# A change to a kernel

A Trainium2 kernel in Tile. Each change is traced through the code before it is run; then its result is given, and at the end why.

## The inputs

From the reference program:

~~~python
D_MODEL = 1024
BATCH = 1
SEQ = 512
DEPTH = 2
HEAD_DIM = 64
N_HEADS_A = D_MODEL // (2 * HEAD_DIM)
N_HEADS_B = D_MODEL // (2 * HEAD_DIM)
N_KV_B = N_HEADS_B // 4
N_HEADS_C = D_MODEL // HEAD_DIM
WINDOW_B = 128
DILATION_PAIRS = ((128, 1), (512, 4), (2048, 16))
BLOCK = 128
D_FF = 4 * D_MODEL
EPS = 1e-6
EVEN_IN_WIDTH = 3 * N_HEADS_A * HEAD_DIM + N_HEADS_B * HEAD_DIM + 2 * N_KV_B * HEAD_DIM
EVEN_MIX_WIDTH = (N_HEADS_A + N_HEADS_B) * HEAD_DIM
ODD_IN_WIDTH = 3 * N_HEADS_C * HEAD_DIM + N_HEADS_C
ODD_MIX_WIDTH = N_HEADS_C * HEAD_DIM
kernel_name = "hybrid_dilated_swa_sink_fox_sqrelu"
_drawn_inputs = setup_inputs
def setup_inputs(seed: int = 0) -> dict:
    key = jax.random.key(seed)
    ks = jax.random.split(key, 18)
    n_even = (DEPTH + 1) // 2
    n_odd = DEPTH // 2
    d = D_MODEL
    def nrm(k, shape, fan_in):
        return jax.random.normal(k, shape, jnp.float32) * fan_in ** -0.5
    def gain(k, shape):
        return 1.0 + 0.02 * jax.random.normal(k, shape, jnp.float32)
    return {
        "x": jax.random.normal(ks[0], (BATCH, SEQ, d), jnp.float32),
        "g_mix": gain(ks[1], (DEPTH, d)),
        "g_mlp": gain(ks[2], (DEPTH, d)),
        "w_in_even": nrm(ks[3], (n_even, d, EVEN_IN_WIDTH), d),
        "a_q_gain": gain(ks[4], (n_even, HEAD_DIM)),
        "a_k_gain": gain(ks[5], (n_even, HEAD_DIM)),
        "b_q_gain": gain(ks[6], (n_even, HEAD_DIM)),
        "b_k_gain": gain(ks[7], (n_even, HEAD_DIM)),
        "b_sinks": 0.5 * jax.random.normal(ks[8], (n_even, N_HEADS_B), jnp.float32),
        "w_out_even": nrm(ks[9], (n_even, EVEN_MIX_WIDTH, d), EVEN_MIX_WIDTH),
        "w_in_odd": nrm(ks[10], (n_odd, d, ODD_IN_WIDTH), d),
        "b_forget": jax.random.uniform(ks[11], (n_odd, N_HEADS_C), jnp.float32, 2.0, 6.0),
        "c_q_gain": gain(ks[12], (n_odd, HEAD_DIM)),
        "c_k_gain": gain(ks[13], (n_odd, HEAD_DIM)),
        "w_out_odd": nrm(ks[14], (n_odd, ODD_MIX_WIDTH, d), ODD_MIX_WIDTH),
        "w_up": nrm(ks[15], (DEPTH, d, D_FF), d),
        "w_down": nrm(ks[16], (DEPTH, D_FF, d), D_FF),
    }
def setup_inputs(seed=0):
    import zlib
    import numpy as np
    out = dict(_drawn_inputs(seed))
    spreads = {}
    factors = {'g_mix': 4.632,
     'a_q_gain': 8.0,
     'a_k_gain': 8.0,
     'b_q_gain': 8.0,
     'b_k_gain': 8.0,
     'c_q_gain': 8.0,
     'c_k_gain': 8.0,
     'b_sinks': 64.0}
    for name, (base, spread) in spreads.items():
        noise = np.random.default_rng([zlib.crc32(name.encode()), seed]).standard_normal(out[name].shape)
        drawn = base * np.exp(spread * noise) if base else spread * noise
        out[name] = __import__('jax').numpy.asarray(drawn.astype(out[name].dtype))
    for name, factor in factors.items():
        out[name] = (out[name] * factor).astype(out[name].dtype)
    return out
~~~

## The kernel

This version passes the check below. Parts that the changes do not touch are left out, as marked.

~~~python
# ... lines 1 to 4 stand in the diff
from concourse import mybir
from concourse.masks import make_identity
F32 = mybir.dt.float32
F32R = mybir.dt.float32r
BF16 = mybir.dt.bfloat16
I32 = mybir.dt.int32
AF = mybir.ActivationFunctionType
OP = mybir.AluOpType
AX = mybir.AxisListType
PSUM = bass.MemoryType.PSUM
P = 128
S = 512
D = 1024
DC = D // P
NT = S // P
FF = 4096
HD = 64
EPS = 1e-6
BIG = 1e30
HA = 8
HC = 16
RAW = 4
NHI = 7
NLO = 7
PAT_OP = (('pool', 'pool'), ('pool', 'dve'), ('pool', 'dve'), ('act', 'pool'))
SQ = (4, 4, 5, 5, 6, 6, 7, 7, 10)
R = 6
PAT_START = (('act', 'dve'), ('act', 'dve'))
WARM = 24
# ... lines 34 to 39 stand in the diff
XL = ((0, 0, 256), (0, 256, 512), (1, 0, 512), (1, 0, 0))
SQP = 5
SENG_W = 'vvvv'
FIN15 = (0, 0, 1, 3, 5)
REST = 11
UNP = True
LD1 = 6
PRE0 = 3
LS = 2
FIN = (0, 0, 1, 1, 2)
FIND = (0, 3, 7, 12, 17)
SCALE = (12, 14, 16, 18)
FIN12 = (0, 5)
RPL = 22
SC3 = (1, 3, 5, 7)
STATS = 3
# ... lines 56 to 62 stand in the diff
YLO = 'dve'
SSQ = "vector"
def trunk(ctx, tc, x, g_mix, g_mlp, w_in_even, a_q_gain, a_k_gain, b_q_gain, b_k_gain, b_sinks,
          w_out_even, w_in_odd, b_forget, c_q_gain, c_k_gain, w_out_odd, w_up, w_down, out):
    nc = tc.nc
    slopes = (2.0 ** (-8.0 * np.arange(1, 17) / 16)).astype(np.float32)
    consts = ctx.enter_context(tc.tile_pool(name="consts", bufs=1))
    small = ctx.enter_context(tc.tile_pool(name="small", bufs=2))
    act = ctx.enter_context(tc.tile_pool(name="act", bufs=14))
    wp = ctx.enter_context(tc.tile_pool(name="wp", bufs=3))
    ps = ctx.enter_context(tc.tile_pool(name="ps", bufs=1, space=PSUM))
    dram = ctx.enter_context(tc.tile_pool(name="dram", bufs=1, space=bass.MemoryType.DRAM))
    def bank(tag, name):
        return ps.tile([P, 512], F32, tag=tag, bufs=BANKS[tag], name=name)
    def slot(name):
        return act.tile([P, 2, 512], F32R, tag="act", name=name)
    def acc_slot(name):
        return act.tile([P, 2, 512], F32, tag="acc", bufs=4, name=name)
    ident = consts.tile([P, P], F32, name="ident")
    make_identity(nc, ident)
    identb = consts.tile([P, P], BF16, name="identb")
    nc.vector.tensor_copy(identb, ident)
    ones = consts.tile([P, P], F32, name="ones")
    nc.vector.memset(ones, 1.0)
    warm = consts.tile([P, 1], F32, name="warm")
    nc.scalar.activation(warm, ones[:, :1], AF.Exp)
    gcol = consts.tile([P, 40], F32, name="gcol")
    gg = consts.tile([P, 3], F32, name="gg")
    nsink = consts.tile([P, HA], F32, name="nsink")
    bfor = consts.tile([P, HC], F32, name="bfor")
    maskb = consts.tile([P, P], BF16, name="maskb")
    nc.gpsimd.memset(maskb, 0.0)
    nc.gpsimd.affine_select(out=maskb, in_=maskb, pattern=[[-1, P]], compare_op=OP.is_ge, fill=-BIG,
                            base=0, channel_multiplier=1)
    xsp = dram.tile([DC // 2, P, 2, 512], F32, name="xsp")
# ... lines 98 to 103 stand in the diff
        y, t1 = (small.tile([P, NT * 8], F32, tag=f"rsq{i}", name="rsq")[:, :NT * n]
                 .rearrange("p (t h) -> p t h", h=n) for i in range(2))
        b = small.tile([P, NT * 8], I32, tag="rsqb", name="rsqb")[:, :NT * n].rearrange("p (t h) -> p t h", h=n)
        nc.vector.tensor_scalar(b, v.bitcast(I32), 1, None, op0=OP.logical_shift_right)
        nc.vector.tensor_scalar(y.bitcast(I32), b, -1.0, float(0x5f3759df), op0=OP.mult, op1=OP.add)
        for k in range(3):
            nc.vector.scalar_tensor_tensor(t1, v, -0.5, y, op0=OP.mult, op1=OP.mult)
            nc.vector.tensor_mul(t1, t1, y)
            nc.vector.scalar_tensor_tensor(dst if k == 2 else y, t1, 1.5, y, op0=OP.add, op1=OP.mult)
    def col_stats(ms):
        v = small.tile([P, NT], F32, tag="msv", name="msv")
        nc.vector.tensor_scalar(v, ms, 1.0 / D, EPS, op0=OP.mult, op1=OP.add)
        nc.vector.tensor_scalar_mul(ecol, v, EPS)
        rsqrt_small(rcol.unsqueeze(2), v.unsqueeze(2))
    def in_order(m):
        if cnt["start"]:
            tc.keep_in_program_order(m)
    def split(dst_h, dst_l, src, eng, lo="dve"):
        if eng == "act":
            in_order(nc.scalar.copy(dst_h, src))
        elif eng == "pool":
            nc.gpsimd.tensor_scalar(dst_h, src, 1.0, 1.0, op0=OP.mult, op1=OP.mult)
        else:
            nc.vector.tensor_copy(dst_h, src)
        in_order((nc.gpsimd if lo == "pool" else nc.vector).tensor_sub(dst_l, src, dst_h.bitcast(F32)))
    def scale_split(dst_h, dst_l, src, g):
        in_order(nc.scalar.activation(dst_h, src, AF.Copy, scale=g))
        in_order(nc.vector.scalar_tensor_tensor(dst_l, src, g, dst_h.bitcast(F32), op0=OP.mult, op1=OP.subtract))
    def mm3(o, wh, wl, xh, xl, start, stop, pin=False, more=False):
        m = nc.tensor.matmul(o, wh, xh, start=start, stop=False, skip_group_check=more)
        if pin:
            tc.keep_in_program_order(m)
        nc.tensor.matmul(o, wl, xh, start=False, stop=False, skip_group_check=more)
        nc.tensor.matmul(o, wh, xl, start=False, stop=stop, skip_group_check=more)
    def parts(src, eng):
# ... lines 139 to 144 left out
        raw = wp.tile([P, kw, w], F32, tag="wraw", bufs=RAW, name="wraw")
# ... lines 146 to 155 left out
    def layer_attention(li, hT, w_in, w_out, stats=None):
        with ExitStack() as c2:
            ap = c2.enter_context(tc.tile_pool(name=f"att{li}", bufs=1, reuse_waits="tile"))
            if li == 0:
                dist = ap.tile([P, 512], mybir.dt.float16, tag="dist", name="dist")
                lt = ap.tile([P, 512], F32, tag="lt", name="lt")
                lb = ap.tile([P, 256], BF16, tag="lb", name="lb")
            vset = [ap.tile([P, NT, 4, P], F32R, tag=f"v{i}", name=f"v{i}") for i in range(2)]
            p3 = ap.tile([P, 2, 512], F32R, tag="PT3", name="PT3")
            nc.gpsimd.memset(p3[:, :, 256:384].bitcast(F32), 0.0)
            def project(cols, use, pat=PAT_ATT, ahead=False):
                n = sum(b - a for a, b in cols)
                outs = [bank("pA", f"pj{t}") for t in range(NT)]
                pairs = 0
                kw = 4 if n == 256 else 2
                w = 1024 // kw if n <= 512 and n in (256, 512) else n
                for k0 in range(0, DC, kw):
                    srcs, o = [], 0
                    for a, b in cols:
                        srcs.append((0, o, w_in[k0 * P:(k0 + kw) * P, a:b]))
                        o += b - a
                    ws = load_w(srcs, w, kw, pat)
                    if ahead:
                        yield 0
                    last = k0 + kw == DC
                    for m in range(NT if last else kw):
                        for k, t in ([(k0 + kk, m) for kk in range(kw)] if last else [(k0 + m, t) for t in range(NT)]):
                            kk = k - k0
                            o = outs[t][:, :n]
                            ts = slice(t * P, (t + 1) * P)
                            xh, xl = hT[k][:, 0, ts], hT[k][:, 1, ts]
                            hi, lo = ws[kk]
                            nc.tensor.matmul(o, xh, hi[:, :n], start=k == 0, stop=False)
                            nc.tensor.matmul(o, xh, lo[:, :n], start=False, stop=False)
                            nc.tensor.matmul(o, xl, hi[:, :n], start=False, stop=k == DC - 1)
                            pairs += 1
                            if pairs % GRAIN == 0:
# ... lines 193 to 225 stand in the diff
                for h in range(2):
                    r = slice(h * HD, (h + 1) * HD)
                    r2 = slice((1 - h) * HD, (2 - h) * HD)
# ... lines 229 to 237 stand in the diff
                    k = ap.tile([P, 2, 512], F32R, tag="K", bufs=3, name="K")
                    r = slice(h * HD, (h + 1) * HD)
                    for r2 in (r, slice((1 - h) * HD, (2 - h) * HD)):
                        nc.sync.dma_start(k[r2].bitcast(F32), both[r].bitcast(F32))
                    ks.append(k)
                return ks
            def prep_v(outs, off, nh, i):
                V = vset[i % 2]
                for t in range(NT):
                    src = outs[t][:, off:off + nh * HD].rearrange("p (h d) -> p h d", d=HD)
                    scale_split(V[:, t, :nh, :HD], V[:, t, :nh, HD:], src, rcol[:, t:t + 1])
                return V
            def scores(q, k, j, kind, h, pr):
                bias = ap.tile([P, 512], F32, tag="bias", bufs=2, name="bias")
                if kind == "a":
                    nc.vector.scalar_tensor_tensor(bias, dist, -8.0 * float(slopes[HA + h]), lt, op0=OP.mult, op1=OP.add)
                elif kind == "b":
                    nc.vector.scalar_tensor_tensor(bias[:, :256], dist[:, 256:], -8.0 * float(slopes[h]), lb,
                                                   op0=OP.mult, op1=OP.add)
                else:
                    nc.sync.dma_start(bias, csp[h:h + 1, :].to_broadcast([P, S]))
                negm = small.tile([P, NT], F32, tag="negm", name="negm")
                den = small.tile([P, NT], F32, tag="den", name="den")
                rden = small.tile([P, NT], F32, tag="rden", name="rden")
                ps_ = []
                for i in range(NT):
                    qs = q[:, j, i * P:(i + 1) * P]
                    s = bank("pB", "S")
                    if kind == "b":
                        k0 = max(i - 1, 0) * P
                        n, nv = 256, (P if i == 0 else 256)
                    else:
                        k0 = 0
                        nv = (i + 1) * P
                        n = max(nv, 256)
                    nc.tensor.matmul(s[:, :n], qs, k[:, 0, k0:k0 + n], start=True, stop=False)
                    nc.tensor.matmul(s[:, :n], qs, k[:, 1, k0:k0 + n], start=False, stop=kind != "c")
# ... lines 275 to 277 left out
                    elif kind == "a":
# ... lines 279 to 281 left out
                    p = ap.tile([P, (i + 1) * P + (4 if i < 2 else 0)], F32, tag=f"P{i}", bufs=2, name="P")
# ... lines 283 to 286 left out
                    nc.vector.tensor_tensor_reduce(
                        out=p[:, :nv], in0=s[:, :nv], in1=b, op0=OP.add, op1=OP.min, scale=-0.125,
# ... lines 289 to 291 left out
                    pr.append(p)
                    ps_.append(p[:, :nv])
                    if i >= 2:
                        i0 = 0 if i == 2 else 3
                        nc.vector.reciprocal(rden[:, i0:i + 1], den[:, i0:i + 1])
                        for n in range(i0, i + 1):
                            if PSC[n] == "a":
                                nc.scalar.activation(ps_[n], ps_[n], AF.Copy, scale=rden[:, n:n + 1])
                            else:
                                nc.gpsimd.tensor_scalar(ps_[n], ps_[n], rden[:, n:n + 1], 1.0, op0=OP.mult, op1=OP.mult)
                    yield
            def values(pr, kind, V, vs, yf, j):
                pts = []
                for c in range(NT):
                    pt = bank("pB", "PT")
                    blocks = [i for i in range(c, NT) if kind != "b" or i <= c + 1]
                    n = len(blocks) * P
                    for i in blocks:
                        kb = c - (max(i - 1, 0) if kind == "b" else 0)
                        nc.tensor.transpose(pt[:, (i - c) * P:(i - c + 1) * P],
                                            pr[i][:, kb * P:(kb + 1) * P], ident)
# ... lines 313 to 316 left out
                    elif c == 2:
# ... lines 318 to 322 left out
                    nc.scalar.copy(dst[:, 0], pt[:, :n])
                    nc.vector.tensor_sub(dst[:, 1], pt[:, :n], dst[:, 0].bitcast(F32))
                    pts.append((rhs, cols))
                    yield
                po = bank("pB", "O")
                for n_, c in enumerate((0, 2, 1, 3) if kind == "b" else (0, 1, 2, 3)):
                    rhs, cols = pts[c]
                    for part in range(2):
                        nc.tensor.matmul(po[:, cols], V[:, c, vs], rhs[:, part], start=n_ == 0 and part == 0,
                                         stop=n_ == 3 and part == 1, skip_group_check=True)
                r = slice(j * HD, (j + 1) * HD)
                nc.scalar.copy(yf[r], po[HD:])
                nc.vector.tensor_add(yf[r], po[:HD], yf[r])
                yield
            ys = [None] * 8
            def head_values(prev):
                if prev is None:
                    return
                pr, kind, V, vs, yf, j, n = prev
                yield from values(pr, kind, V, vs, yf, j)
                if j:
                    y = slot(f"y{li}_{n}")
                    ys[n] = y
                    split(y[:, 0], y[:, 1], yf, "act", YLO)
            last_head = [None]
            pair = []
            def attend(get, koff, V, vslot, kind, h0, np_, y0, then=None):
                for p_ in range(np_):
                    q, kk = pair.pop(0) if pair else get(p_)
                    yf = ap.tile([P, 512], F32, tag="yf", bufs=1, name="yf")
                    yield
                    for j in range(2):
                        h = h0 + 2 * p_ + j
                        pr = []
                        old = head_values(last_head[0])
# ... lines 358 to 366 stand in the diff
                            yield
                        last_head[0] = (pr, kind, V(), vslot(2 * p_ + j), yf, j, y0 + p_)
            def last_values():
                for _ in head_values(last_head[0]):
                    yield
                last_head[0] = None
            def chain(*gens):
                for g in gens:
                    yield from g
            def run(att, dense, points):
                a = d = 0
# ... lines 378 to 389 stand in the diff
                if dense is not None:
                    for _ in dense:
                        pass
            accs = []
            def out_weights(pairs, c0):
                np_ = len(pairs)
                w = 1024 // np_
                runs, k = [], 0
                while k < np_:
                    m = k
                    while m + 1 < np_ and pairs[m + 1] == pairs[m] + 1:
                        m += 1
                    runs.append((k, 0, w_out[pairs[k] * P:(pairs[m] + 1) * P, c0 * P:c0 * P + w]))
                    k = m + 1
                return load_w(runs, w, np_, PAT_OP)
            def out_part(pairs, first, finish=None, tiles=None):
# ... lines 406 to 411 stand in the diff
                        tiles[c0] = out_weights(pairs, c0)
                    ws = tiles[c0]
                    cw = slice(e * P, (e + 1) * P)
                    if first and c % 2 == 0:
                        xl = wp.tile([P, 2, 512], F32, tag="wraw", bufs=RAW, name="xl")
                        nc.sync.dma_start(xl, xsp[c // 2])
                        accs.append(acc_slot(f"acc{li}_{c // 2}"))
                    o = bank("pA", "op")
                    for kk, n in enumerate(pairs):
                        mm3(o, ws[kk][0][:, cw], ws[kk][1][:, cw], ys[n][:, 0], ys[n][:, 1], kk == 0, kk == np_ - 1)
                    a = accs[c // 2][:, c % 2]
# ... lines 423 to 429 stand in the diff
                def use(outs):
                    st["v", g] = prep_v(outs, 0, 4, i)
                return use
            def qk_use(key, nh, *sq):
                def use(outs):
                    st["qk", key] = norm_heads(outs, nh, *sq)
                return use
            def all_of(gen):
                for _ in gen:
                    pass
            if li == 0:
                def qk_a(g):
                    return project([(g * 256, g * 256 + 256), (512 + g * 256, 512 + g * 256 + 256)], qk_use(g, 8),
                                   *((PAT_START, True) if g == 0 else ()))
                def v_a(g):
# ... lines 445 to 451 stand in the diff
                    def use(outs):
                        st["v", 3] = prep_v(outs, P, 2, 1)
                        st["k", "b"] = norm_heads(outs, 2)
                    return project([(2048, 2304)], use, PAT_START)
                def get_b(p_):
                    if p_ == 0:
                        st["kb"] = prep_k(st["k", "b"], 0, gg[:, 1:2])
                    k = st["kb"][p_ // 2]
                    return prep_q(st["qk", "b"], p_ * P), [k, k]
                def att_b(then):
                    return attend(get_b, 0, lambda: st["v", 3], lambda j: j // 4, "b", 0, 4, 4, then)
                tables, first, qk0 = make_tables(ap, dist, lt, lb), start(ap, hT), qk_a(0)
                next(tables)
                for i, n in enumerate((1, 1 + 8 // GRAIN, 1 + 8 // GRAIN, 1 + 8 // GRAIN)):
                    cnt["start"] = i < STARTPIN
                    next(first)
                    for _ in range(n):
                        next(qk0)
                    if i == 0:
                        next(tables)
                cnt["start"] = False
                for _ in range(8 // GRAIN):
                    next(qk0)
                next(first)
                all_of(qk0)
                all_of(v_a(0))
# ... lines 478 to 484 stand in the diff
                    return project([(g * 256, g * 256 + 256), (1024 + g * 256, 1024 + g * 256 + 256)], qk_use(g, 8))
                def v_c(g):
                    return project([(2048 + g * 256, 2048 + g * 256 + 256)], v_use(g, g))
                def vf_c():
                    def use(outs):
                        forget(ap, outs)
                        v_use(0, 0)(outs)
# ... lines 492 to 498 stand in the diff
                g = vf_c()
                for _ in range(STATS):
                    next(g)
                stats()
                all_of(g)
                all_of(qk_c(0))
# ... lines 505 to 511 stand in the diff
            return accs, finish
    def squares(c, a, ssum, pool, on_pool=0):
        if c == 0:
            nc.scalar.activation(ssum, a, AF.Square)
        else:
            sq = pool.tile([P, 512], F32, tag="b", bufs=2, name="sqx")
            nc.scalar.activation(sq, a, AF.Square)
            (nc.gpsimd if c < on_pool else nc.vector).tensor_add(ssum, ssum, sq)
    def token_sums(ssum, pin=False):
        pc = bank("pB", "pc")
        for t in range(NT):
            m = nc.tensor.matmul(pc[:, t:t + 1], ssum[:, t * P:(t + 1) * P], ones[:, :1], start=True, stop=True)
            if pin:
                tc.keep_in_program_order(m)
        return pc[:, :NT]
    def start(ap, hT):
        xt = [acc_slot(f"x{i}") for i in range(4)]
        def load_x(half, a, b):
            for i in range(2):
                nc.sync.dma_start(xt[2 * half + i][:, :, a:b],
                                  x[0, i * 256:(i + 1) * 256, half * 512 + a:half * 512 + b]
                                  .rearrange("(t p) d -> p t d", p=P))
        def gains(rows, n, o):
            pg = bank("pA", "pg")
            nc.tensor.transpose(pg[:, :n], rows[:n, :], ident[:n, :n])
            in_order(nc.vector.tensor_copy(gcol[:, o:o + n], pg[:, :n]))
        def chunk(c):
            pt = bank("pB", "xT")
            for t in range(NT):
                m = nc.tensor.transpose(pt[:, t * P:(t + 1) * P],
                                        xt[c // 4 * 2 + t // 2][:, t % 2, (c % 4) * P:(c % 4 + 1) * P], ident)
                if PEPIN:
                    in_order(m)
            h = slot(f"h0_{c}")
            scale_split(h[:, 0], h[:, 1], pt, gcol[:, c:c + 1])
            hT.append(h)
            def spill():
                if c % 2 == 0:
                    xs.append(ap.tile([P, 2, 512], F32, tag="qk", bufs=4, name="xs"))
                nc.scalar.copy(xs[-1][:, c % 2], pt)
# ... lines 552 to 555 left out
        for _ in range(WARM):
            nc.tensor.matmul(w[:, :P], identb, identb, start=True, stop=True)
        xs, todo = [], []
        ms = small.tile([P, 2, NT], F32, tag="ms0", name="ms0")
        rows = ap.tile([P, P], F32, tag="P0", bufs=2, name="rows")
        nc.sync.dma_start(rows[:16], g_mix.rearrange("l (c p) -> (l c) p", p=P))
        for pair, (half, a, b) in enumerate(XL):
            if b:
                load_x(half, a, b)
            if pair == 0:
                gains(rows, 16, 0)
            for c in (2 * pair, 2 * pair + 1):
                todo.append(chunk(c))
            yield
# ... lines 570 to 572 left out
            if pair % 2:
                half = pair // 2
                for t in range(NT):
                    junk = ap.tile([P, 512], F32, tag="sq", bufs=1, name="junk")
                    m = nc.scalar.activation(junk, xt[2 * half + t // 2][:, t % 2], AF.Square,
# ... lines 578 to 582 left out
        for i, g in enumerate((a_q_gain, a_k_gain, b_q_gain, b_k_gain, c_q_gain, c_k_gain)):
            nc.sync.dma_start(rows[16 + i:17 + i, :].rearrange("o (r d) -> o r d", r=2),
                                bass.AP(tensor=g.tensor, offset=g.offset, ap=[[HD, 1], [0, 2], [1, HD]]))
        sink = small.tile([P, HA], F32, tag="sink", name="sink")
        nc.sync.dma_start(sink, bass.AP(tensor=b_sinks.tensor, offset=b_sinks.offset, ap=[[0, P], [1, HA]]))
        nc.gpsimd.tensor_scalar(nsink, sink, -1.0, 1.0, op0=OP.mult, op1=OP.mult)
# ... lines 589 to 592 left out
        nc.vector.tensor_mul(gg, gcol[:, 32:38:2], gcol[:, 33:38:2])
        yield
    def make_tables(ap, dist, lt, lb):
# ... lines 596 to 603 left out
        in_order(nc.vector.tensor_scalar(lt, dist, 128.0, None, op0=OP.is_le))
        for m in (3, 15):
            in_order(nc.vector.tensor_scalar(mi, di, m, None, op0=OP.bitwise_and))
            in_order(nc.vector.tensor_scalar(f, mi, 0.0, None, op0=OP.is_equal))
            in_order(nc.vector.tensor_add(lt, lt, f))
        in_order(nc.vector.tensor_scalar(f, dist, 0.0, None, op0=OP.is_ge))
        in_order(nc.vector.tensor_mul(lt, lt, f))
        yield
        in_order(nc.vector.tensor_scalar(f, lt, 0.0, -8.0 * BIG, op0=OP.is_equal, op1=OP.mult))
        for n in (2, 3):
            in_order(nc.vector.tensor_scalar(mf, lt, float(n), float(8 * np.log(n)), op0=OP.is_equal, op1=OP.mult))
            in_order(nc.vector.tensor_add(f, f, mf))
        in_order(nc.vector.tensor_copy(lt, f))
        in_order(nc.vector.tensor_scalar(f[:, :256], dist[:, 256:], 0.0, -8.0 * BIG, op0=OP.is_lt, op1=OP.mult))
        in_order(nc.vector.tensor_scalar(lb, dist[:, 256:], 128.0, -8.0 * BIG, op0=OP.is_ge, op1=OP.mult))
        in_order(nc.vector.tensor_add(lb, lb, f[:, :256]))
        yield
    def forget(ap, outs):
        z = ap.tile([P, NT, HC], F32, tag="fz", name="fz")
        for t in range(NT):
            nc.vector.scalar_tensor_tensor(z[:, t], outs[t][:, 256:256 + HC], rcol[:, t:t + 1], bfor,
                                           op0=OP.mult, op1=OP.add)
        pz = bank("pB", "pz")
        for t in range(NT):
# ... lines 628 to 633 left out
        nc.vector.scalar_tensor_tensor(lf, pz[:HC], 0.0, e, op0=OP.min, op1=OP.subtract)
        nc.vector.tensor_scalar_mul(lf, lf, -8.0)
        one = ap.tile([HC, S], F32, tag="sq", bufs=2, name="one")
        nc.vector.memset(one, 1.0)
        cc = ap.tile([HC, S], F32, tag="yf", bufs=1, name="cc")
        nc.vector.tensor_tensor_scan(cc, one, lf, 0.0, op0=OP.mult, op1=OP.add)
        nc.scalar.dma_start(csp, cc)
    def mlp(li, accs, attention_end, last):
        with ExitStack() as c2:
            mp = c2.enter_context(tc.tile_pool(name=f"mlp{li}", bufs=1, reuse_waits="tile"))
# ... lines 644 to 656 left out
            def halves(dst_h, dst_l, src):
                sca(nc.scalar.copy(dst_h, src))
                late.append(lambda: vec(nc.vector.tensor_sub(dst_l, src, dst_h.bitcast(F32))))
# ... lines 660 to 664 left out
            def finish(c, a):
                scale_split(xin[:, 0, c], xin[:, 1, c], a, gcol[:, 16 + 8 * li + c:17 + 8 * li + c])
# ... lines 667 to 677 left out
            def mean_squares():
                if last:
                    vec(nc.vector.tensor_scalar(r2col, token_sums(ssum, True), 1.0 / D, EPS, op0=OP.mult, op1=OP.add))
# ... lines 681 to 684 left out
                vec(nc.vector.tensor_scalar(ssum, pr, 1.0 / D, EPS, op0=OP.mult, op1=OP.add))
# ... lines 686 to 690 left out
            def scale_residual(dp, eng="gg"):
                for e in range(2):
                    scale(accs[dp][:, e], eng[e])
            r2col = small.tile([P, NT], F32, tag="r2col", name="r2col")
            items = [("U", u) for u in range(4)]
            for g in range(4):
                if g < 3:
                    items.append(("U", 4 * g + 4))
                if last:
                    items.append(("T", g))
# ... lines 701 to 705 left out
            for j, it in enumerate(items):
                first.append(len(pos))
                pos += [(j, p) for p in range({"D": 7, "T": 28}.get(it[0], 4))]
            NP = len(pos)
            raws, sums, ready, res, store = {}, {}, {}, {}, {}
            wd = w_down[li].rearrange("(u e p) c -> e p u c", e=2, p=P)
            def load(j):
# ... lines 713 to 715 left out
                raws[j] = [wp.tile([P, 4, 256], F32, tag="wraw", bufs=RAW, name="wraw") for _ in range(2)]
                for h in range(2):
                    if it[0] != "U":
                        src = wd[h, :, 4 * it[1]:4 * it[1] + 4, it[2] * 256:it[2] * 256 + 256]
                    else:
                        src = w_up[li, h * 512:(h + 1) * 512, it[1] * 256:it[1] * 256 + 256].rearrange(
# ... lines 722 to 724 left out
            def load_t(n):
                for j, it in enumerate(items):
                    q = LOADS.get(n - first[j]) if it[0] == "T" else None
                    if q is None:
                        continue
# ... lines 730 to 732 left out
                            r = wp.tile([P, 2, 512], F32, tag="wraw", bufs=RAW, name="wraw")
# ... lines 734 to 738 left out
            def sums_t(n):
# ... lines 740 to 744 left out
                a11, a12, a21, s = (raws.get((j, q, kp)) for q in (11, 12, 21, 22))
                if i == 1:
                    vec(nc.vector.tensor_add(s, a21, s))
                elif i == 2:
                    vec(nc.vector.tensor_sub(s, s, a11))
                elif i == 3:
                    vec(nc.vector.tensor_sub(a21, a11, a21))
                elif i == 4:
# ... lines 753 to 755 left out
            def ws(j, i):
# ... lines 757 to 761 left out
                op, x, y = {1: (OP.add, quarter(j, 21), quarter(j, 22)), 2: (OP.subtract, sums.get((j, 1)), quarter(j, 11)),
                            3: (OP.subtract, quarter(j, 11), quarter(j, 21)),
                            4: (OP.subtract, quarter(j, 12), sums.get((j, 2)))}[i]
# ... lines 765 to 769 left out
            ORDER = ((11, "b11", "X"), (1, "t1", "Z"), (2, "t2", "Y"), (4, "b22", "Z"), (3, "t3", "Y"), (12, "b21", "X"),
# ... lines 771 to 778 left out
            def prep(n):
# ... lines 780 to 782 left out
                if items[j][0] == "T":
                    i = {1: 22, 2: 22, 3: 21, 4: 22, 22: 220}.get(ORDER[p // 4][0], ORDER[p // 4][0])
# ... lines 785 to 798 left out
            def up(j, p, hi, lo):
                if p % 2 == 0:
                    res[j, p] = bank(("pA", "pB")[items[j][1] % 2 if last else j % 2], "up")
# ... lines 802 to 818 left out
            def direct_end(j, p):
# ... lines 820 to 827 left out
                h = slot("hn")
                g = gcol[:, 8 * (li + 1) + c:8 * (li + 1) + c + 1]
                sca(nc.scalar.activation(h[:, 0], a, AF.Copy, scale=g))
                vec(nc.vector.scalar_tensor_tensor(h[:, 1], a, g, h[:, 0].bitcast(F32), op0=OP.mult, op1=OP.subtract))
                squares(c, a, res["ssum2"], sq_pool)
                hn.append(h)
                if c % 2:
                    nc.scalar.dma_start(xsp[dp], accs[dp])
            def product(j, p, hi, lo):
                it = items[j]
                _, name, bk = ORDER[p]
# ... lines 839 to 849 left out
            def product_t(j, p, hi, lo):
                i, k = divmod(p, 4)
                _, name, bk = ORDER[i]
                new = (j, bk) not in res
                if new:
                    res[j, bk] = [bank("pB" if bk == "Z" else "pA", bk) for _ in range(2)]
# ... lines 856 to 858 left out
                if p == 2:
                    res[j, "Y"] = [bank("pA", "Y") for _ in range(2)]
# ... lines 861 to 871 left out
                if j == len(items) - 1 and i == 6:
                    res["end", k] = hi, lo
                    block(0, k, hi, lo)
                    if k == 3:
                        for kk in range(4):
                            block(1, kk, *res["end", kk])
# ... lines 878 to 880 left out
            def combine_t(j, p):
                if p % 4 != 3:
                    return
                i, _, bk = ORDER[p // 4]
                for b in range(2):
                    o = res[j, bk][b]
                    if i == 11:
                        sca(nc.scalar.copy(res[j, "Y"][b], o))
                        continue
# ... lines 890 to 892 left out
                    vec(nc.vector.scalar_tensor_tensor(a, o, r2col[:, m:m + 1], a, op0=OP.mult, op1=OP.add))
# ... lines 894 to 896 left out
            def rest_T(n):
                e, t, b = n // 4, n // 2 % 2, n % 2
                if b == 0:
                    pool_, tag, bufs = {(0, 0): (act, "act", 14), (0, 1): (mp, "rest", 1)}.get((e, t), (act, "acc", 4))
# ... lines 901 to 906 left out
                sca(nc.scalar.copy(rest[e, t][:, b], pt))
# ... lines 908 to 913 left out
            def combine(j, p):
                i, _, bk = ORDER[p]
                o = res[j, bk]
                a = accs[items[j][2]]
                if i == 11:
                    sca(nc.scalar.copy(res[j, "Y"], o))
# ... lines 920 to 923 left out
            def unit_end(j):
                u = items[j][1]
                v = res[j]
                def square():
                    for e in range(2):
                        sca(nc.scalar.activation(v[:, e], v[:, e], AF.Square))
                def whole(e):
                    s = slot("s") if u < 15 else mp.tile([P, 2, 512], F32R, tag="t24", bufs=2, name="s")
                    halves(s[:, 0], s[:, 1], v[:, e])
                    store[u, e] = s
                def part(e):
                    sca(nc.scalar.activation(v[:, e], v[:, e], AF.Square))
# ... lines 936 to 939 left out
                if not last and u >= 12:
# ... lines 941 to 944 left out
                def b_part():
                    s = mp.tile([P, 2, 256], F32R, tag="b11", bufs=5, name="b11")
                    halves(s[:, 0], s[:, 1], v[:, 0, :256])
                    s2 = slot("b2")
# ... lines 949 to 951 left out
                def t_part(i):
                    if i and u % 4 == 0 and u:
                        s = mp.tile([P, 2, 512], F32R, tag="t24", bufs=2, name="t24")
                    else:
                        s = slot("t13" if i == 0 else "t24")
# ... lines 957 to 963 left out
            def at(n, f):
                todo.setdefault(n, []).append(f)
            def plan(j):
# ... lines 967 to 970 left out
                if not last and u >= 12:
# ... lines 972 to 976 left out
            class sq_pool:
                @staticmethod
                def tile(shape, dt, tag=None, bufs=None, name=None):
                    return mp.tile([P, 512], F32, tag="sq", bufs=2, name=name)
# ... lines 981 to 983 left out
            if last:
# ... lines 985 to 991 left out
            def end(n):
# ... lines 993 to 996 left out
                if not last and items[j] == ("U", 15):
                    if p % 2:
                        unit_end(j)[p // 2]()
                elif n + 1 == NP or pos[n + 1][0] != j:
# ... lines 1001 to 1004 left out
            for _ in range(PRE0):
# ... lines 1006 to 1015 left out
            for n, (j, p) in enumerate(pos):
# ... lines 1017 to 1020 left out
                end(n - 1)
# ... lines 1022 to 1025 left out
            end(NP - 1)
# ... lines 1027 to 1031 left out
            if last:
                return None
            return hn, lambda: col_stats(token_sums(res["ssum2"]))
    accs, end = layer_attention(0, [], w_in_even[0], w_out_even[0])
    hT, stats = mlp(0, accs, end, False)
    accs, end = layer_attention(1, hT, w_in_odd[0], w_out_odd[0], stats)
    mlp(1, accs, end, True)
_INS = ["x", "g_mix", "g_mlp", "w_in_even", "a_q_gain", "a_k_gain", "b_q_gain", "b_k_gain", "b_sinks",
        "w_out_even", "w_in_odd", "b_forget", "c_q_gain", "c_k_gain", "w_out_odd", "w_up", "w_down"]
def kernel(**inputs):
    import concourse.bacc as bacc
    from concourse.bass_utils import run_bass_kernel_spmd
    nc = bacc.Bacc("TRN2", target_bir_lowering=False, num_devices=1)
    arrays, args = {}, []
    for name in _INS:
        a = np.ascontiguousarray(inputs[name])
        arrays[f"in_{name}"] = a
        args.append(nc.dram_tensor(f"in_{name}", a.shape, mybir.dt.from_np(a.dtype), kind="ExternalInput").ap())
    o = nc.dram_tensor("out_0", (1, S, D), F32, kind="ExternalOutput").ap()
    with tile.TileContext(nc) as tc:
        with ExitStack() as ctx:
# ... lines 1053 to 1055 left out
~~~

## The check

Each version is built for the chip and then run in the instruction-level simulator with its race detector on. The run must end, and the outputs must be finite and agree with the reference within bounds. A version can fail by a data race, a semaphore race, a deadlock, NaN or inf, wrong values, a read of memory that it has not written, or a refusal by the build. The simulator fills memory that was never written with NaN and refuses most reads of bytes that still belong to an earlier tile. Tile gives a tile its slot at its first write; tiles of one tag take their slots in the order in which the code first writes them, while other ready work may be reordered; a deadlock over slots is found when the kernel is built. The race detector takes semaphore waits and drains, with what follows from them, as order. Queue order serves between TensorE's matmuls and transposes, except in the row-tile case below; on another engine it does not order a compute instruction's write after an earlier compute instruction's read, whatever the distance. It also counts as data races, when nothing orders them, two engines on one PSUM bank and 32-partition quadrant, reads included; two matmuls from different row tiles of one tiling mode into one bank and quadrant; and two Pool instructions in which different Q7 cores both read or both write the same 16 partitions, the cores being counted from each operand's start partition. A wait on an engine's compute instruction covers its earlier compute instructions. Most reads of SBUF or PSUM bytes last written under another tensor's name are refused, padding included.

## Change 1, to the kernel above

~~~diff
--- before.py
+++ after.py
@@ -1,4 +1,4 @@
-from contextlib import ExitStack
+from contextlib import ExitStack, contextmanager
 import numpy as np
 import concourse.bass as bass
 import concourse.tile as tile
@@ -34,6 +34,8 @@
 PSC = 'ggga'
 GRAIN = 4
 PRE = 0
+LATER = 100
+LATER_PAIR = 40
 STARTPIN = 4
 JPIN = 1
 PEPIN = True
@@ -56,7 +58,7 @@
 PINS = 'pgva'
 TENG = 'vvvv'
 BANKS = {'pA': 4, 'pB': 4}
-SKEW = 200
+SKEW = 300
 LAGS = (1, 1, 1)
 PAT_MLP = (("act", "dve"),)
 PAT_ATT = (('pool', 'dve'), ('pool', 'pool'))
@@ -98,6 +100,11 @@
     csp = dram.tile([HC, S], F32, name="csp")
     rcol = consts.tile([P, NT], F32, name="rcol")
     ecol = consts.tile([P, NT], F32, name="ecol")
+    @contextmanager
+    def later(n):
+        tc.cur_priority += n
+        yield
+        tc.cur_priority -= n
     cnt = {"hi": 0, "start": STARTPIN}
     def rsqrt_small(dst, v):
         n = v.shape[2]
@@ -193,33 +200,39 @@
                                 yield GRAIN / 32 * n
                 use(outs)
                 yield 0
-            def norm_heads(outs, nh, sq_tag="sq", sq_bufs=1 + li):
+            def norm_heads(outs, nh):
                 w = nh * HD
-                qk = [ap.tile([P, 2, 512], F32, tag="qk", bufs=4, name="qk") for _ in range(2)]
+                if nh > 2:
+                    qk = [ap.tile([P, 2, 512], F32, tag="qk", bufs=4, name="qk") for _ in range(2)]
+                else:
+                    qk = act.tile([P, 2, 512], F32, tag="acc", bufs=4, name="kb")
+                    qk = [qk[:, i].rearrange("p (t c) -> p t c", t=2) for i in range(2)]
                 ss = small.tile([P, NT, 8], F32, tag="ss", name="ss")
                 for t in range(NT):
-                    q = qk[t // 2][:, t % 2, :w]
-                    nc.scalar.copy(q, outs[t][:, :w])
-                    sq = ap.tile([P, 512], F32, tag=sq_tag, bufs=sq_bufs, name="sq")
-                    nc.scalar.activation(sq[:, :w], outs[t][:, :w], AF.Square)
-                    nc.vector.reduce_sum(ss[:, t, :nh], sq[:, :w].rearrange("p (h d) -> p h d", d=HD), axis=AX.X)
-                v = small.tile([P, NT, 8], F32, tag="ssv", name="ssv")
-                nc.vector.scalar_tensor_tensor(v[:, :, :nh], ss[:, :, :nh], 1.0 / HD,
-                                               ecol.unsqueeze(2).to_broadcast([P, NT, nh]), op0=OP.mult, op1=OP.add)
-                rs = small.tile([P, NT, 8], F32, tag="rs", name="rs")
-                rsqrt_small(rs[:, :, :nh], v[:, :, :nh])
-                for t in range(NT):
-                    q = qk[t // 2][:, t % 2, :w].rearrange("p (h d) -> p h d", d=HD)
-                    nc.vector.tensor_mul(q, q, rs[:, t, :nh].unsqueeze(2).to_broadcast([P, nh, HD]))
+                    nc.scalar.copy(qk[t // 2][:, t % 2, :w], outs[t][:, :w])
+                with later(LATER):
+                    for t in range(NT):
+                        q = qk[t // 2][:, t % 2, :w]
+                        sq = ap.tile([P, 512], F32, tag="sq", bufs=1 + li, name="sq")
+                        nc.scalar.activation(sq[:, :w], q, AF.Square)
+                        nc.vector.reduce_sum(ss[:, t, :nh], sq[:, :w].rearrange("p (h d) -> p h d", d=HD), axis=AX.X)
+                    v = small.tile([P, NT, 8], F32, tag="ssv", name="ssv")
+                    nc.vector.scalar_tensor_tensor(v[:, :, :nh], ss[:, :, :nh], 1.0 / HD,
+                                                   ecol.unsqueeze(2).to_broadcast([P, NT, nh]), op0=OP.mult, op1=OP.add)
+                    rs = small.tile([P, NT, 8], F32, tag="rs", name="rs")
+                    rsqrt_small(rs[:, :, :nh], v[:, :, :nh])
+                    for t in range(NT):
+                        q = qk[t // 2][:, t % 2, :w].rearrange("p (h d) -> p h d", d=HD)
+                        nc.vector.tensor_mul(q, q, rs[:, t, :nh].unsqueeze(2).to_broadcast([P, nh, HD]))
                 return qk
             def head_T(qk, off):
                 pt = bank("pB", "qkT")
                 for t in range(NT):
                     nc.tensor.transpose(pt[:, t * P:(t + 1) * P], qk[t // 2][:, t % 2, off:off + P], ident)
                 return pt
-            def prep_q(qk, off):
+            def prep_q(qk, off, last=False):
                 pt = head_T(qk, off)
-                both = act.tile([P, 2, 512], F32R, tag="acc", bufs=4, name="qs")
+                both = slot("qs") if last else act.tile([P, 2, 512], F32R, tag="acc", bufs=4, name="qs")
                 nc.scalar.copy(both[:, 0], pt)
                 nc.vector.tensor_sub(both[:, 1], pt, both[:, 0].bitcast(F32))
                 q = ap.tile([P, 2, 512], F32R, tag="Q", bufs=2, name="Q")
@@ -229,9 +242,9 @@
                     nc.sync.dma_start(q[r, h].bitcast(F32), both[r, 0].bitcast(F32))
                     nc.sync.dma_start(q[r2, h].bitcast(F32), both[r, 1].bitcast(F32))
                 return q
-            def prep_k(qk, off, g):
+            def prep_k(qk, off, g, last=False):
                 pt = head_T(qk, off)
-                both = act.tile([P, 2, 512], F32R, tag="acc", bufs=4, name="ks")
+                both = slot("ks") if last else act.tile([P, 2, 512], F32R, tag="acc", bufs=4, name="ks")
                 scale_split(both[:, 0], both[:, 1], pt, g)
                 ks = []
                 for h in range(2):
@@ -358,9 +371,11 @@
                         for i, _ in enumerate(scores(q, kk[j], j, kind, h, pr)):
                             yield
                             if j and i == PRE and p_ + 1 < np_:
-                                pair.append(get(p_ + 1))
+                                with later(LATER_PAIR):
+                                    pair.append(get(p_ + 1))
                             elif j and i == PRE and then is not None and then[0] in st:
-                                pair.append(then[1](0))
+                                with later(LATER_PAIR):
+                                    pair.append(then[1](0))
                             if i >= LAGS["abc".index(kind)] and next(old, 0) is None:
                                 yield
                         for _ in old:
@@ -378,12 +393,13 @@
                 while att is not None:
                     (a0, d0), (a1, d1) = next((p, q) for p, q in zip(points, points[1:]) if a < q[0] or q is points[-1])
                     if dense is not None and d < d0 + (d1 - d0) * (a - a0) / (a1 - a0):
-                        c = next(dense, None)
-                        if c is None:
+                        c = next(dense, "end")
+                        if c == "end":
                             dense = None
-                        else:
+                        elif c is not None:
                             d += c
-                    elif next(att, "end") == "end":
+                            continue
+                    if next(att, "end") == "end":
                         att = None
                     else:
                         a += 1
@@ -406,6 +422,8 @@
                 np_ = len(pairs)
                 w = 1024 // np_
                 tiles = tiles or {}
+                while any(ys[n] is None for n in pairs):
+                    yield None
                 for c in range(DC):
                     c0, e = c // (w // P) * (w // P), c % (w // P)
                     if c0 not in tiles:
@@ -423,7 +441,7 @@
                     nc.vector.tensor_add(a, o, xl[:, c % 2] if first else a)
                     if finish is not None:
                         finish(c, a)
-                    yield 32 * np_
+                    yield 16 * np_
             tiles = {}
             st = {}
             def v_use(g, i):
@@ -445,7 +463,7 @@
                     return project([(1024 + g * 256, 1024 + g * 256 + 256)], v_use(g, 0), PAT_START if g == 0 else PAT_ATT)
                 def get_a(g, p_):
                     qk = st["qk", g]
-                    return prep_q(qk, p_ * P), prep_k(qk, 256 + p_ * P, gg[:, 0:1])
+                    return prep_q(qk, p_ * P, g == 1), prep_k(qk, 256 + p_ * P, gg[:, 0:1], g == 1)
                 def att_a(g, then=None):
                     return attend(lambda p_: get_a(g, p_), 256, lambda: st["v", g], lambda j: j, "a", 4 * g, 2, 2 * g, then)
                 def kv_b():
@@ -478,7 +496,7 @@
                 run(chain(att_a(0, (("qk", "b"), get_b)), att_b((("qk", 1), lambda p_: get_a(1, p_))), att_a(1), last_values()),
                     chain(kv_b(), project([(1536, 2048)], qk_use("b", 8)), qk_a(1), v_a(1),
                           out_part([0, 1, 4, 5], True), out_part([6, 7], False)),
-                    [(0, SKEW / 2), (33, 768 + SKEW), (109, 1536 + SKEW), (152, 2930)])
+                    [(0, SKEW), (33, 768 + SKEW), (109, 1536 + SKEW), (152, 2304)])
                 last = [2, 3]
             else:
                 def qk_c(g):
@@ -492,7 +510,7 @@
                     return project([(2048, 2304), (3072, 3088)], use, PAT_START)
                 def get_c(g, p_):
                     qk = st["qk", g]
-                    return prep_q(qk, p_ * P), prep_k(qk, 256 + p_ * P, gg[:, 2:3])
+                    return prep_q(qk, p_ * P, g == 3), prep_k(qk, 256 + p_ * P, gg[:, 2:3], g == 3)
                 def att_c(g):
                     return attend(lambda p_: get_c(g, p_), 256, lambda: st["v", g], lambda j: j, "c", 4 * g, 2, 2 * g,
                                   (("qk", g + 1), lambda p_: get_c(g + 1, p_)) if g < 3 else None)
@@ -505,7 +523,7 @@
                 run(chain(*[att_c(g) for g in range(4)], last_values()),
                     chain(*[f(g) for g in range(1, 4) for f in (qk_c, v_c)],
                           out_part([0, 1, 2, 3], True), out_part([4, 5], False)),
-                    [(0, SKEW / 2), (33, 768 + SKEW), (71, 1536 + SKEW), (109, 2304 + SKEW), (152, 3700)])
+                    [(0, SKEW), (33, 768 + SKEW), (71, 1536 + SKEW), (109, 2304 + SKEW), (152, 3072)])
                 last = [6, 7]
             def finish(f):
                 all_of(out_part(last, False, f, tiles))
~~~

### Trace

1. The hunks in order:
- `contextmanager` is imported.
- `LATER = 100` and `LATER_PAIR = 40` are added, and `SKEW` goes from 200 to 300.
- `later(n)` adds n to `tc.cur_priority` and takes it off again.
- `norm_heads` copies all four `outs` banks (pA) first and squares from the SBUF copy. For `nh == 2` it uses one `acc` tile instead of two `qk` tiles. The `sq_tag` parameter goes.
- `prep_q` and `prep_k` gain `last`, which puts `both` in tag `act` (14 slots) instead of `acc` (4 slots).
- The two pair preparations in `attend` are wrapped in `later`.
- `run` takes "end" and None apart.
- `out_part` yields None until its `ys` exist, and yields `16 * np_`.
- `get_a` and `get_c` pass `g == 1` and `g == 3`; both point lists change.

2. Signatures. `qk_use` still calls `norm_heads(outs, nh, *sq)`. The printed callers are `qk_use(g, 8)` and `qk_use("b", 8)`, so `sq` is empty and the two-argument form fits. `last` inside `prep_q` is a parameter, so the later list `last = [2, 3]` does not reach it. `later` is defined in `trunk` before any use, and none of the `with later(...)` bodies holds a yield, so a suspended generator cannot leave the priority raised. What the scheduler does with `cur_priority` is not printed. The semaphores come from the dependences that the code order gives, so a shifted priority alters time, not which value is read.

3. The `kb` tile. `qk[:, i].rearrange("p (t c) -> p t c", t=2)` gives [128, 2, 256]. With nh = 2, w = 128, so the copies write columns 0:128 of each of the four quarters. `head_T` reads `qk[t // 2][:, t % 2, 0:128]`. Are unwritten columns read? The square, the multiply and the transpose all stop at 128, so no. ScalarE copies PSUM to SBUF, then reads that copy: legal operands. All `acc` tiles are [P, 2, 512] of 4-byte elements, so the slot size is unchanged. Space does not grow.

4. The step count of `att`. A pair yields once. A head with an old head yields 4 times in `scores`, 3 times with `old` interleaved and twice in the rest: 9. A pair is thus 19, and the first head has only 4, so the first group is 33 and the next boundaries fall at 109 for layer 0 and 71, 109 for layer 1. This agrees with the points.

5. The `run` loop. A number is added and the loop continues, including 0. None falls through to one `att` step. "end" drops `dense` and also takes an `att` step. Could `while any(ys[n] is None ...)` spin for ever? Only in the drain after `att` ends, or in `all_of`. By then `last_values()` has run inside the chain and set the final `ys`. Within the loop each None advances `att`. No spin.

6. Layer 0, dense totals: `kv_b` 256, b 512, `qk_a(1)` 512, `v_a(1)` 256, hence 1536; then 8 × 64 and 8 × 32 reach 2304, the last point. At a = 0 the target is 300, so `kv_b` is emitted whole before the first head, and `kb` takes one `acc` slot after x0..x3. `get_b(0)` comes at about a = 24 with a target near 858, so `("qk", "b")` (768) exists. While `kb` is held, three `acc` slots remain for short-lived `qs` and `ks`.

7. `acc` against the accumulators. `out_part` starts once d passes 1536, at a near 79, and waits for `ys[5]`, which is set near a = 80. The first accumulator and `get_b(3)` (a near 81) are emitted close together: one or two held slots plus one `qs` out of 4. Accumulator four comes at c = 6, d = 1920, a near 117. Does anything ask for `acc` after that, when all four are held until the MLP? `get_a(1, 1)` comes near a = 119, and would starve, but it passes `g == 1` and goes to `slot("qs")`. That closes the deadlock suspicion.

8. `act` slots in layer 0. At `get_a(1, 0)`, a near 100, d is about 1745, past 1536, so every projection reading `hT` is already emitted. The tag has held 8 `hT` and y0, y1, y4, y5, y6: 13. `qs` is the 14th; `ks` can take a slot that an `hT` tile or `qs` gives back. `qs` ends at its DMAs, which need a `Q` slot (2, one held by the current pair). `ks` needs two `K` slots of 3; the current head holds one. None of these waits for the later y tiles. No cycle.

9. Layer 1: projections total 2304, reached near a = 94, and `get_c(3, 0)` is at about a = 100. `("qk", 3)` exists from d = 2048, a near 81. `get_c(2, 1)`, the last `acc` user, is at about a = 81, before the first accumulator at 94. `get_c(3, ·)` uses `act`: 8 `hT` whose readers are all emitted, and five or six y. Closed likewise.

10. `vset` overwritten too early by the larger skew? Tile orders by code, so a write emitted before the old readers would change values. `v_a(1)` writes `vset[0]` after d = 1536 (a near 79); group a(0) finishes its values by a near 43. In layer 1, `v_c(2)` writes `vset[0]` when the target passes 1536, a near 57, against readers ending near 43. `v_c(3)` writes `vset[1]` after a = 94, against readers ending near 81. Values hold.

11. The `qk` tag (4). After the four `xs` tiles of `start`, layer 0 now takes a0 2, b 2, a1 2; a1 is written near a = 54 and the last read of a0 is emitted near a = 6. Layer 1: c2 near a = 44 reuses c0 (last read near 6); c3 near 82 reuses c1 (last read near 43). No tile waits on a reader emitted later.

12. Delayed work and pB. `qkT` with +40 must still be first written before later pB tiles. It waits for normalised `qk`, whose +100 instructions need `sq`, `small` and no pB bank or later tile. That is delay, not a cycle. pA frees from copies of normal priority.

13. Weighing: nothing found is a fault. The riskiest new accesses are the held `acc` slots beside `both`; `slot("qs") if last else` closes it for both layers. What is left open is how `cur_priority` acts in the scheduler. The forecast is a pass.

Verdict before the run: it passes the check (chance of passing: 83 in 100).

### Result

The version passed the check.

## Why change 1 passed

A near version deadlocked:

~~~text
DeadlockException: Deadlock detected!
Tile qs_2496 (needed by I-2497, InstTensorCopy from kernel.py::236) is waiting for a slot of tag 'acc' of pool 'act' (bufs=4); all of that tag's slots are held by acc0_0_2023, acc0_1_2150, acc0_2_2323, acc0_3_2447.
Tile wraw_2997 (needed by I-2999, InstDMACopy from kernel.py::741) is waiting for a slot of tag 'wraw' (without tag= or offset=, a tile's tag is its name) of pool 'wp' (bufs=4); all of that tag's slots are held by wraw_2865, wraw_2970, wraw_2971, wraw_2996.
If the tiles on a line above must be live at the same time, raise bufs= for their tag or give some of them another tag.
  line 1069, in kernel: with tile.TileContext(nc) as tc:
~~~

From that version to this one:

~~~diff
--- before.py
+++ after.py
@@ -231,7 +231,7 @@
                     nc.tensor.transpose(pt[:, t * P:(t + 1) * P], qk[t // 2][:, t % 2, off:off + P], ident)
                 return pt
-            def prep_q(qk, off):
+            def prep_q(qk, off, last=False):
                 pt = head_T(qk, off)
-                both = act.tile([P, 2, 512], F32R, tag="acc", bufs=4, name="qs")
+                both = slot("qs") if last else act.tile([P, 2, 512], F32R, tag="acc", bufs=4, name="qs")
                 nc.scalar.copy(both[:, 0], pt)
                 nc.vector.tensor_sub(both[:, 1], pt, both[:, 0].bitcast(F32))
@@ -243,7 +243,7 @@
                     nc.sync.dma_start(q[r2, h].bitcast(F32), both[r, 1].bitcast(F32))
                 return q
-            def prep_k(qk, off, g):
+            def prep_k(qk, off, g, last=False):
                 pt = head_T(qk, off)
-                both = act.tile([P, 2, 512], F32R, tag="acc", bufs=4, name="ks")
+                both = slot("ks") if last else act.tile([P, 2, 512], F32R, tag="acc", bufs=4, name="ks")
                 scale_split(both[:, 0], both[:, 1], pt, g)
                 ks = []
@@ -464,5 +464,5 @@
                 def get_a(g, p_):
                     qk = st["qk", g]
-                    return prep_q(qk, p_ * P), prep_k(qk, 256 + p_ * P, gg[:, 0:1])
+                    return prep_q(qk, p_ * P, g == 1), prep_k(qk, 256 + p_ * P, gg[:, 0:1], g == 1)
                 def att_a(g, then=None):
                     return attend(lambda p_: get_a(g, p_), 256, lambda: st["v", g], lambda j: j, "a", 4 * g, 2, 2 * g, then)
@@ -511,5 +511,5 @@
                 def get_c(g, p_):
                     qk = st["qk", g]
-                    return prep_q(qk, p_ * P), prep_k(qk, 256 + p_ * P, gg[:, 2:3])
+                    return prep_q(qk, p_ * P, g == 3), prep_k(qk, 256 + p_ * P, gg[:, 2:3], g == 3)
                 def att_c(g):
                     return attend(lambda p_: get_c(g, p_), 256, lambda: st["v", g], lambda j: j, "c", 4 * g, 2, 2 * g,
~~~

The change could most easily have broken at the four `acc` slots. The early `out_part` opens accumulators with `accs.append(acc_slot(f"acc{li}_{c // 2}"))`, tag `acc`, `bufs=4`. All four stay live until the MLP, so a tile of that tag that the same layer's attention first writes after the fourth can never get a slot.

The near version shows exactly this: `qs_2496` waits for tag `acc`, whose slots are held by `acc0_0_2023`, `acc0_1_2150`, `acc0_2_2323` and `acc0_3_2447`. The prefix `acc0` places it in layer 0, where the query preparation emitted after the fourth accumulator is the second pair of `att_a(1)`. The `wraw` line is likely a consequence: the weight stream backs up behind work that cannot proceed.

The passing version sends that staging tile elsewhere: `both = slot("qs") if last else ...`, with `prep_q(qk, p_ * P, g == 1)` in `get_a`. Tag `act` has 14 buffers. `get_c` does the same with `g == 3` for layer 1.

The deciding rule, from the message and the code: a tile can never take a slot of a tag whose every slot is held by tiles that are released only by work that itself waits for that tile.

On a chip. No chip run of this version is shown, and a pass in the simulator leaves that open.

The trace in hindsight. The forecast was right, and step 7 decided it: it found that `get_a(1, 1)` "would starve, but it passes `g == 1`", the failure of the near run.

Step 6 holds in "At a = 0 the target is 300, so `kv_b` is emitted whole": each of its eight counted yields gives `GRAIN / 32 * n`, which is 32 with n = 256, so the total is 256, below 300.

Steps 2 and 12 rested on a guess about `cur_priority`; the pass settles that for this build. Step 8 rested on slot releases and partly left-out lines; the pass settles that doubt as well.

To carry over. When a change starts long-lived accumulators earlier, list every short-lived tile of the same tag that the code writes after the last accumulator, and check that each has another tag or a free slot.
